# Reordered start of the PLE phase and third norm, ScalarE-seeded square sums, and shifted gate steps in the FFN opening and group loop

A Trainium2 kernel in raw Bass, reviewed for correctness before it was run.

## The reference

~~~python
import jax, jax.numpy as jnp
from jax import lax
import numpy as np
D_MODEL = 1024
BATCH = 1
SEQ = 1024
DEPTH = 1
D_PLE = 256
GLA_HEADS = 4
GLA_DK = 64
GLA_DV = 128
GLA_KEY = GLA_HEADS * GLA_DK
GLA_VAL = GLA_HEADS * GLA_DV
GLA_GATE_RANK = 16
GLA_GATE_NORM = 16.0
GLA_CHUNK = 64
POOL_WINDOWS = (2, 4, 8, 16)
POOL_GROUPS = len(POOL_WINDOWS)
POOL_WIDTH = D_MODEL - GLA_VAL
POOL_GC = POOL_WIDTH // POOL_GROUPS
D_MIX = GLA_VAL + POOL_WIDTH
D_IN = 2 * GLA_KEY + 2 * GLA_VAL + GLA_GATE_RANK + POOL_WIDTH
D_FF = ((8 * D_MODEL + 3 * 256 - 1) // (3 * 256)) * 256
EPS = 1e-6
kernel_name = "hybrid_gla_multiscale_pool_block"
def rmsnorm(x, g):
    xf = x.astype(jnp.float32)
    y = xf * lax.rsqrt(jnp.mean(xf * xf, axis=-1, keepdims=True) + EPS)
    return (y * g.astype(jnp.float32)).astype(x.dtype)
def gla_chunked(q, k, v, gk):
    B, T, H, DK = q.shape
    DV = v.shape[-1]
    C = GLA_CHUNK
    N = T // C
    def to_chunks(a):
        return a.astype(jnp.float32).reshape(B, N, C, H, a.shape[-1]).transpose(1, 0, 3, 2, 4)
    qc = to_chunks(q) * (DK ** -0.5)
    kc = to_chunks(k)
    vc = to_chunks(v)
    bc = jnp.cumsum(to_chunks(gk), axis=3)
    mask = jnp.tril(jnp.ones((C, C), dtype=bool))[:, :, None]
    def step(S, inp):
        qi, ki, vi, bi = inp
        diff = bi[:, :, :, None, :] - bi[:, :, None, :, :]
        decay = jnp.exp(jnp.where(mask, diff, -jnp.inf))
        attn = jnp.einsum('bhid,bhjd,bhijd->bhij', qi, ki, decay)
        o = jnp.einsum('bhij,bhjv->bhiv', attn, vi) + \
            jnp.einsum('bhid,bhdv->bhiv', qi * jnp.exp(bi), S)
        b_last = bi[:, :, -1, :]
        S = jnp.exp(b_last)[..., None] * S + jnp.einsum(
            'bhjd,bhjv->bhdv', ki * jnp.exp(b_last[:, :, None, :] - bi), vi)
        return S, o
    S0 = jnp.zeros((B, H, DK, DV), jnp.float32)
    _, o = lax.scan(step, S0, (qc, kc, vc, bc))
    return o.transpose(1, 0, 3, 2, 4).reshape(B, T, H, DV)
def multiscale_pool(u, w_pool, pool_scale):
    B, T, _ = u.shape
    uf = u.astype(jnp.float32).reshape(B, T, POOL_GROUPS, POOL_GC)
    cs = jnp.cumsum(uf, axis=1)
    t = jnp.arange(T)
    outs = []
    for gi, w in enumerate(POOL_WINDOWS):
        c = cs[:, :, gi]
        prev = jnp.pad(c, ((0, 0), (w, 0), (0, 0)))[:, :T]
        cnt = jnp.minimum(t + 1, w).astype(jnp.float32)[None, :, None]
        outs.append((c - prev) / cnt - uf[:, :, gi])
    pooled = jnp.stack(outs, axis=2)
    y = jnp.einsum('btgc,gcd->btgd', pooled, w_pool.astype(jnp.float32))
    y = y.reshape(B, T, POOL_WIDTH) * pool_scale.astype(jnp.float32)
    return y.astype(u.dtype)
def setup_inputs(seed: int = 0) -> dict:
    key = jax.random.key(seed)
    ks = jax.random.split(key, 20)
    f32 = jnp.float32
    def nrm(k, shape, fan_in):
        return jax.random.normal(k, shape, f32) * (fan_in ** -0.5)
    def gain(k, shape):
        return 1.0 + 0.02 * jax.random.normal(k, shape, f32)
    return {
        "x": jax.random.normal(ks[0], (BATCH, SEQ, D_MODEL), f32),
        "p": jax.random.normal(ks[1], (DEPTH, BATCH, SEQ, D_PLE), f32),
        "ln_mix": gain(ks[2], (DEPTH, D_MODEL)),
        "w_in": nrm(ks[3], (DEPTH, D_MODEL, D_IN), D_MODEL),
        "w_gate_lr": nrm(ks[4], (DEPTH, GLA_GATE_RANK, GLA_KEY), GLA_GATE_RANK),
        "b_gate": 0.1 * jax.random.normal(ks[5], (DEPTH, GLA_KEY), f32),
        "gla_norm": gain(ks[6], (DEPTH, GLA_DV)),
        "w_pool": nrm(ks[7], (DEPTH, POOL_GROUPS, POOL_GC, POOL_GC), POOL_GC),
        "pool_scale": gain(ks[8], (DEPTH, POOL_WIDTH)),
        "w_out": nrm(ks[9], (DEPTH, D_MIX, D_MODEL), D_MIX),
        "ln_ffn": gain(ks[10], (DEPTH, D_MODEL)),
        "w_ffn_gate": nrm(ks[11], (DEPTH, D_MODEL, D_FF), D_MODEL),
        "w_ffn_up": nrm(ks[12], (DEPTH, D_MODEL, D_FF), D_MODEL),
        "w_ffn_down": nrm(ks[13], (DEPTH, D_FF, D_MODEL), D_FF),
        "ln_ple": gain(ks[14], (DEPTH, D_MODEL)),
        "w_ple_gate": nrm(ks[15], (DEPTH, D_MODEL, D_MODEL), D_MODEL),
        "w_ple_proj": nrm(ks[16], (DEPTH, D_PLE, D_MODEL), D_PLE),
        "ln_final": gain(ks[17], (D_MODEL,)),
    }
def reference(x, p, ln_mix, w_in, w_gate_lr, b_gate, gla_norm, w_pool, pool_scale,
              w_out, ln_ffn, w_ffn_gate, w_ffn_up, w_ffn_down, ln_ple, w_ple_gate,
              w_ple_proj, ln_final):
    B, T, _ = x.shape
    splits = np.cumsum([GLA_KEY, GLA_KEY, GLA_VAL, GLA_VAL, GLA_GATE_RANK]).tolist()
    h = x
    for i in range(DEPTH):
        a = rmsnorm(h, ln_mix[i])
        z = a @ w_in[i]
        q, k, v, g_out, g_lr, u = jnp.split(z, splits, axis=-1)
        gk = jax.nn.log_sigmoid((g_lr @ w_gate_lr[i] + b_gate[i]).astype(jnp.float32)) / GLA_GATE_NORM
        o = gla_chunked(q.reshape(B, T, GLA_HEADS, GLA_DK),
                        k.reshape(B, T, GLA_HEADS, GLA_DK),
                        v.reshape(B, T, GLA_HEADS, GLA_DV),
                        gk.reshape(B, T, GLA_HEADS, GLA_DK))
        o = rmsnorm(o, gla_norm[i]).reshape(B, T, GLA_VAL).astype(h.dtype)
        o = o * jax.nn.silu(g_out)
        y_pool = multiscale_pool(u, w_pool[i], pool_scale[i])
        mix = jnp.concatenate([o, y_pool], axis=-1) @ w_out[i]
        h = h + mix
        f = rmsnorm(h, ln_ffn[i])
        h = h + (jax.nn.silu(f @ w_ffn_gate[i]) * (f @ w_ffn_up[i])) @ w_ffn_down[i]
        e = rmsnorm(h, ln_ple[i])
        h = h + jax.nn.sigmoid(e @ w_ple_gate[i]) * (p[i].astype(h.dtype) @ w_ple_proj[i])
    return rmsnorm(h, ln_final)
_drawn_inputs = setup_inputs
def setup_inputs(seed=0):
    import zlib
    import numpy as np
    out = dict(_drawn_inputs(seed))
    spreads = {}
    factors = {'ln_mix': 3.132,
     'b_gate': 3.434,
     'gla_norm': 66.372,
     'pool_scale': 59.291,
     'ln_ffn': 13.971,
     'ln_ple': 200.0,
     'ln_final': 23.755,
     'w_ple_gate': 24.136,
     'p': 8.0,
     'w_ple_proj': 8.0}
    for name, (base, spread) in spreads.items():
        noise = np.random.default_rng([zlib.crc32(name.encode()), seed]).standard_normal(out[name].shape)
        drawn = base * np.exp(spread * noise) if base else spread * noise
        out[name] = __import__('jax').numpy.asarray(drawn.astype(out[name].dtype))
    for name, factor in factors.items():
        out[name] = (out[name] * factor).astype(out[name].dtype)
    return out
~~~

## The kernel before

This version passed the check below.

Parts that the change does not touch are left out, as marked.

~~~python
from contextlib import ExitStack
import concourse.bass as bass
from concourse import mybir
F32 = mybir.dt.float32
F32R = mybir.dt.float32r
U32 = mybir.dt.uint32
ALU = mybir.AluOpType
ACT = mybir.ActivationFunctionType
P = 128
T = 1024
D = 1024
KT = D // P
TC = 512
NC = T // TC
C = 128
NCH = T // C
HEADS, DK, DV = 4, 64, 128
KEY, VAL = HEADS * DK, HEADS * DV
KP = KEY // P
RANK = 16
PLE = 256
FF = 2816
BW = 256
BT = BW // P
WINDOWS = (2, 4, 8, 16)
NG = len(WINDOWS)
HK = KT // 2
EW = HK * P
RING = 6
EPS = 1e-6
LEVELS = (64, 32, 16, 8, 4, 2, 1)
NEAR = len(LEVELS) - 1
GROUPS = FF // BW
KB = 1024
OFF_V, OFF_G, OFF_LR = 2 * KEY, 2 * KEY + VAL, 2 * KEY + 2 * VAL
OFF_U = OFF_LR + RANK
Z_Q, Z_K, Z_U, Z_G = 0, 2, 8, 12
BLOCKS_IN = [(OFF_LR, 1), (KEY, 2), (0, 2), (OFF_U, 2), (OFF_U + BW, 2), (OFF_V, 2), (OFF_V + BW, 2), (OFF_G, 2),
             (OFF_G + BW, 2)]
NB = len(BLOCKS_IN)
WARM = 12
LAST_ONES = 4
BLOCK_AT = [sum(KT * P * tiles for _, tiles in BLOCKS_IN[:b]) for b in range(NB + 1)]
Z_OF = {2: Z_Q, 3: Z_U, 4: Z_U + 2, 7: Z_G, 8: Z_G + 2}
FILLS_AFTER = {(2, 0): [("gate", n) for n in range(4)], (2, 3): [("dec", n) for n in range(4)]}
# ... lines 46 to 58 left out
NORM_FILLS = 2 * NC
FILL = {}
# ... lines 61 to 63 left out
F_MIX_END = NORM_FILLS + len(FILL)
def const_rows():
# ... lines 66 to 75 left out
    inv = np.tile(1.0 / np.arange(1, 17, dtype=np.float32), (P, 1))
    return np.ascontiguousarray(np.concatenate([ident, tri] + masks + [inv], axis=1))
def hybrid_block(nc, x_t, p_t, gains_in, w_in, w_gate_lr, b_gate, w_pool, w_out, w_ffn_gate, w_ffn_up,
                 w_ffn_down, w_ple_gate, w_ple_proj, consts, out):
    ctx = ExitStack()
    with ctx:
# ... lines 82 to 187 left out
        pb = [ctx.enter_context(nc.psum_tensor(f"pb{i}", [P, TC], F32)) for i in range(8)]
        def sem(name):
            return ctx.enter_context(nc.semaphore(name))
        class Ring:
            def __init__(self, name, first):
                self.filled, self.drained, self.first = sem(name + "_filled"), sem(name + "_drained"), first
            def bank(self, n):
                return pb[self.first + n % 4]
            def claim(self, n):
                if not isinstance(n, int) or n >= 4:
                    nc.tensor.wait_ge(self.drained, n - 3)
        def u_in(b):
            return 6 + 4 * (b - 2)
        U_OUT = u_in(NB)
        U_PLE = U_OUT + 16
        F_NORM1, F_NORM2 = 0, F_MIX_END
        F_DOWN = F_NORM2 + 3
        F_NORM3 = F_DOWN + 16 * GROUPS
        F_NORM4 = F_NORM3 + NORM_FILLS
        LAST_SUMS, LAST_ROW = (F_NORM4, F_NORM4 + 2, F_NORM4 + 4), (F_NORM4 + 1, F_NORM4 + 3, F_NORM4 + 5)
        LAST_AT = (0, 4, 6, 8)
        proj, aux = Ring("proj", 0), Ring("aux", 4)
        BANK_X, BANK_W, BANK_Y, BANK_V = (proj.bank(U_OUT + 12 + j) for j in range(4))
        SWAPPED = (BANK_X, BANK_V), (BANK_V, BANK_X)
        OPEN_X, OPEN_W, OPEN_V = (BANK_X, BANK_V), (BANK_W, aux.bank(F_NORM2 + 3)), BANK_Y
# ... lines 213 to 249 left out
        p_hi_done, p_lo_done, ple_sig, h_final, y_sq, y_sum, h_gained, y_first, y_second, y_first_pool, y_second_pool, y_mid, y_mid_pool, spread_copied = (
            sem("p_hi_done"), sem("p_lo_done"), sem("ple_sig"), sem("h_final"), sem("y_sq"), sem("y_sum"), sem("h_gained"),
            sem("y_first"), sem("y_second"), sem("y_first_pool"), sem("y_second_pool"), sem("y_mid"), sem("y_mid_pool"), sem("spread_copied"))
        block = ctx.enter_context(nc.Block())
        def in_tile(b, j):
            return (j % 2, j // 2) if b == NB - 1 else (j // 2, j % 2)
        def out_tile(n):
            return (n % 2, n // 2) if n < 4 else (n // NC, n % NC)
        OUT_AT = {out_tile(n): n for n in range(16)}
        def pair_order(n, half):
            return 4 * (n // 2) + 2 * half + n % 2
        PLE_TILES = 18
        def ple_tile(n):
            return (n // NC, n % NC) if n < 12 else (6 + n % 2, min((n - 12) // 2, 1))
        def ple_cols(n):
            return both(ple_tile(n)[1]) if n < 14 else slice(TC + (n - 14) // 2 * BW, TC + (n - 12) // 2 * BW)
        def ple_width(n):
            return TC if n < 14 else BW
        def both(c):
            return slice(c * TC, (c + 1) * TC)
        def slot_of(b):
            return b % 2, (b - 2) // 2
        KEY_PIECE = KT * BW // 4
# ... lines 273 to 276 left out
        OPENING = [(0, 0), (0, 1), (0, 2), (0, 3), (1, 0), (1, 1), (1, 2), (1, 3),
                   (0, 4), (0, 5), (0, 6), (1, 4), (1, 5), (1, 6)]
        OPEN_AT = {key: e for e, key in enumerate(OPENING)}
        D_FIRST = 14
        END = D_FIRST + 18 * (GROUPS - 1)
        N_PROD = 7 * 2 * GROUPS
        N_C = 4 * 2 * GROUPS
# ... lines 284 to 286 left out
        SOURCE = [a11, s1_at, a12, a12, a11, a22, a21]
        OPEN_SOURCE = [SOURCE, [up11[:], s1_at, up12[:], up12[:], up11[:], up22[:], up21[:]]]
# ... lines 289 to 299 left out
        def _(sp):
            def load(s, n, dst, src):
                if not (isinstance(n, int) and n == 0):
                    sp.wait_ge(w_lo_ready[s], n)
                sp.dma_start(dst, src).then_inc(w_landed[s], 16)
            def block_load(b):
                s, n = slot_of(b)
# ... lines 307 to 348 left out
            for b in range(NB + 2, NB + 4):
                block_load(b)
            def matrix_half(w, i, half, dst, landed, free):
                sp.wait_ge(*free)
                sp.dma_start(dst[:], w[i][:, half * HK * BW:(half + 1) * HK * BW].rearrange("p (k n) -> p k n", k=HK)
                             ).then_inc(landed, 16)
            def down_half(i, half, free):
                sp.wait_ge(*free)
                sp.dma_start(raw_d[:], w_ffn_down[i].rearrange("p (k n) -> p k n", k=BT)[:, :, half * (D // 2):(half + 1) * (D // 2)]
                             ).then_inc(d_landed, 16)
            matrix_half(w_ffn_gate, 0, 0, raw_a, a_landed, (w_lo_ready[1], 5))
            matrix_half(w_ffn_gate, 0, 1, raw_b, b_landed, (w_lo_ready[1], 5))
            def up_quarter(dst, half, right, landed):
                part = w_ffn_up[0][:, half * HK * BW:(half + 1) * HK * BW].rearrange("p (k n) -> p k n", k=HK)
                sp.dma_start(dst[:], part[:, :, right * P:(right + 1) * P]).then_inc(landed, 16)
# ... lines 364 to 406 left out
        def _(pool):
# ... lines 408 to 463 left out
            for b in range(NB + 1, NB + 4):
                block_lo(b)
            def entry_lo(first, q, src):
                pool.wait_ge(ent_hi, first + (q + 1))
                kts = src.shape[1]
                nc.gpsimd.tensor_tensor(r_lo[q % RING][:].rearrange("p (k n) -> p k n", k=kts), src,
                                        r_hi[q % RING][:].bitcast(F32).rearrange("p (k n) -> p k n", k=kts), ALU.subtract
                                        ).then_inc(ent_lo, 1)
            def matrix_lo(first, q, sums4, halves16, source=SOURCE, end=7):
                def lo(idx):
                    entry_lo(first, q + idx, source[idx])
                p11, _, p12, _, _, p22, p21 = source
                lo(0)
                pool.wait_ge(b_landed, halves16 + 16)
                nc.gpsimd.tensor_tensor(s1_at, p21, p22, ALU.add).then_inc(sum_done, 1)
                lo(1)
                lo(2)
                nc.gpsimd.tensor_tensor(p21, p11, p21, ALU.subtract).then_inc(sum_done, 1)
                pool.wait_ge(sum_done, sums4 + 2)
                nc.gpsimd.tensor_tensor(p11, s1_at, p11, ALU.subtract).then_inc(sum_done, 1)
                pool.wait_ge(sum_done, sums4 + 3)
                nc.gpsimd.tensor_tensor(p12, p12, p11, ALU.subtract).then_inc(sum_done, 1)
                for idx in range(3, end):
                    lo(idx)
# ... lines 488 to 491 left out
            def opening_sum(mat, nth):
# ... lines 493 to 495 left out
                if nth > 1:
                    pool.wait_ge(sum_done, 4 * mat + nth)
                nc.gpsimd.tensor_tensor(out, a, b, op).then_inc(sum_done, 1)
            opening_lo(0)
            pool.wait_ge(b_landed, 16)
# ... lines 501 to 522 left out
            def gate_lo(b):
                pool.wait_ge(g_hi_ready[b % 2], b // 2 + 1)
                nc.gpsimd.tensor_tensor(g_lo[b % 2][:], g_raw[b % 2][:], g_hi[b % 2][:].bitcast(F32), ALU.subtract
                                        ).then_inc(g_lo_ready[b % 2], 1)
            def proj_lo(b):
                pool.wait_ge(pp_hi_ready, b + 1)
                nc.gpsimd.tensor_tensor(pp_lo[:], pp_raw[:], pp_hi[:].bitcast(F32), ALU.subtract).then_inc(pp_lo_ready, 1)
            pool.wait_ge(gu_lo_ready, 2 * GROUPS)
            gate_lo(0)
            for n in range(16):
                if n == 2:
                    proj_lo(0)
                if n in (4, 6):
                    k = n // 2 - 2
                    pool.wait_ge(p_hi_done, k + 1)
                    nc.gpsimd.tensor_tensor(p_lo[:, k, :], p_raw[:, k, :], p_hi[:, k, :].bitcast(F32), ALU.subtract
                                            ).then_inc(p_lo_done, 1)
                total, sq = sums[:, both(n // KT)], squares[:, n % 2, :]
                pool.wait_ge(e_sq, n + 1)
                if n % KT == 0:
                    nc.gpsimd.tensor_copy(total, sq).then_inc(e_sum, 1)
                else:
                    pool.wait_ge(e_sum, n)
                    nc.gpsimd.tensor_tensor(total, total, sq, ALU.add).then_inc(e_sum, 1)
            for b in range(1, 4):
                gate_lo(b)
                proj_lo(b)
            pool.wait_ge(h_gained, 14)
            pool.wait_ge(spread_copied, 1)
            pool.wait_ge(y_sum, 16)
            for m in range(4, KT):
                nc.gpsimd.tensor_tensor(h[:, m, both(0)], h[:, m, both(0)], rms_all[:, both(0)], ALU.mult
# ... lines 555 to 558 left out
            for m in range(4, KT):
                nc.gpsimd.tensor_tensor(h[:, m, cols], h[:, m, cols], rms_all[:, cols], ALU.mult).then_inc(y_mid_pool, 1)
            pool.wait_ge(h_gained, PLE_TILES)
            pool.wait_ge(spread_copied, 3)
            cols = ple_cols(16)
            for m in range(6, KT):
                nc.gpsimd.tensor_tensor(h[:, m, cols], h[:, m, cols], rms_all[:, cols], ALU.mult).then_inc(y_second_pool, 1)
        @block.scalar
        def _(act):
            def hi_weights(s, n, size, used=None):
                act.wait_ge(w_landed[s], n * 16 + 16)
                if used is not None:
# ... lines 571 to 578 left out
            def root(norm, c):
                act.wait_ge(aux.drained, (F_NORM1, F_NORM2, F_NORM3)[norm] + 2 * c + 1)
                nc.scalar.activation(stat[:, 1, 4 * c:4 * c + 4], stat[:, 0, 4 * c:4 * c + 4], ACT.Sqrt
                                     ).then_inc(root_ready, 1)
            def hi_tile(m, c, gain, hi, hi_sem):
                nc.scalar.activation(hi[:, m, both(c)], h[:, m, both(c)], ACT.Copy,
                                     scale=gains[:, gain, m:m + 1]).then_inc(hi_sem, 1)
            def square(n, m, c, sq_sem, sum_sem):
                if n >= 2:
                    act.wait_ge(sum_sem, n - 1)
                nc.scalar.activation(squares[:, n % 2, :], h[:, m, both(c)], ACT.Square).then_inc(sq_sem, 1)
            act.wait_ge(ones_ready, 1)
            nc.scalar.activation(stat[:, 2, 0:1], ones[:, 0:1], ACT.Sqrt)
# ... lines 592 to 598 left out
            def square_x(n):
# ... lines 600 to 602 left out
                dst = squares[:, n % 2, :] if m else sums[:, both(c)]
                nc.scalar.activation(dst, h[:, m, both(c)], ACT.Square).then_inc(x_sq, 1)
            for n in range(KT):
                square_x(n)
# ... lines 607 to 685 left out
            def entry_hi(q, src, *waits):
                for w in waits:
                    act.wait_ge(*w)
                kts = src.shape[1]
                nc.scalar.copy(r_hi[q % RING][:].rearrange("p (k n) -> p k n", k=kts), src).then_inc(ent_hi, 1)
            def matrix_hi(q, idx, sums4, halves16, *waits):
                ready = [(a_landed, halves16 + 16), (sum_done, sums4 + 1), (b_landed, halves16 + 16), (sum_done, sums4 + 4),
                         (sum_done, sums4 + 3), (b_landed, halves16 + 16), (sum_done, sums4 + 2)][idx]
                entry_hi(q, SOURCE[idx], ready, *waits)
            def product_copy(idx, prods7, c4, up):
                if idx not in (0, 1, 4, 5):
                    return
                act.wait_ge(prod_done, prods7 + (idx + 1))
                if idx == 0:
                    act.wait_ge(c_done, c4)
                if idx == 5:
                    act.wait_ge(c_done, c4 + 1)
                x, v = SWAPPED[up]
                dst, bank = {0: (c_s1, x), 1: (c_s5, BANK_W), 4: (c_s2, x), 5: (c_s1, v)}[idx]
                nc.scalar.copy(dst[:], bank[:]).then_inc(copy_done, 1)
            def gate_act(g2, k):
                act.wait_ge(gate_scaled, g2 + (k + 1))
                nc.scalar.activation(gate_c[:, k, :], gate_c[:, k, :], ACT.Silu).then_inc(gate_silu, 1)
            def gu_high(g2, k, hi):
                act.wait_ge(gu_ready, g2 + (k + 1))
                nc.scalar.copy(hi[:, k, :], gate_c[:, k, :]).then_inc(gu_hi_ready, 1)
            def opening_hi(e, *waits):
# ... lines 713 to 715 left out
                ready = [first, (sum_done, 4 * mat + 1), third, (sum_done, 4 * mat + 4), (sum_done, 4 * mat + 3), sixth,
                         (sum_done, 4 * mat + 2)][idx]
                entry_hi(e, OPEN_SOURCE[mat][idx], ready, *waits)
            def opening_copy(p, dst, bank, *waits):
                act.wait_ge(prod_done, p + 1)
                for w in waits:
                    act.wait_ge(*w)
                nc.scalar.copy(dst[:], bank[:]).then_inc(copy_done, 1)
            def sum_high(hi, raw, k, nth):
                act.wait_ge(t_sum, 3 * k + nth)
# ... lines 726 to 767 left out
            opening_hi(12, (prod_done, 7))
            opening_hi(13, (prod_done, 8))
            opening_copy(8, c_s2, OPEN_X[0])
            def second_gate_hi(q):
                matrix_hi(D_FIRST + q, q, 8, 16, (prod_done, D_FIRST + q - 5))
            second_gate_hi(0)
            opening_copy(9, c_s1, OPEN_V, (c_done, 2))
            second_gate_hi(1)
            second_gate_hi(2)
            gate_act(0, 0)
            opening_copy(11, c_s2, OPEN_X[1], (c_done, 3))
            opening_copy(12, c_s1, OPEN_V, (c_done, 5))
            gate_act(0, 1)
            second_gate_hi(3)
            second_gate_hi(4)
            def ffn_steps(d, last=False):
                def released(q):
                    if q < 0:
                        return [(prod_done, d * 14 + 14), (aux.filled, d * 16 + F_DOWN)]
                    if q < 7:
# ... lines 788 to 800 left out
                    elif q < 18:
                        entry_hi(D_FIRST + q, down_piece(q - 16), (d_landed, d * 32 + 32), *released(q - 6))
                    elif not last:
                        matrix_hi(D_FIRST + q, q - 18, d * 8 + 16, d * 32 + 48, *released(q - 6))
                    elif q < 22:
                        entry_hi(D_FIRST + q, down_piece(q - 18), (d_landed, d * 32 + (48 if q < 20 else 64)), *released(q - 6))
                for k in range(18):
                    step_hi(k + 5)
                    if k == 0:
                        for tile in range(BT):
                            gu_high(d * 2, tile, gu_hi)
                    if k < 7:
                        product_copy(k, d * 14 + 14, d * 8 + 8, 0)
                    elif k < 9:
                        gate_act(d * 2 + 2, k - 7)
                    elif k < 16:
                        product_copy(k - 9, d * 14 + 21, d * 8 + 12, 1)
            with act.Fori(0, GROUPS - 2) as d:
                ffn_steps(d)
            ffn_steps(GROUPS - 2, last=True)
            def gate_high(b, *used):
                act.wait_ge(g_landed[b % 2], 16 * (b // 2) + 16)
                act.wait_ge(*used)
                nc.scalar.copy(g_hi[b % 2][:], g_raw[b % 2][:]).then_inc(g_hi_ready[b % 2], 1)
            def proj_high(b, *used):
                act.wait_ge(pp_landed, 16 * b + 16)
                act.wait_ge(*used)
                nc.scalar.copy(pp_hi[:], pp_raw[:]).then_inc(pp_hi_ready, 1)
            for tile in range(BT):
                gu_high(2 * GROUPS - 2, tile, end_hi)
            gate_high(0, prod_done, N_PROD)
            for n in range(16):
                if n == 2:
                    proj_high(0, ent_lo, END + 4)
                if n in (4, 6):
                    k = n // 2 - 2
                    act.wait_ge(p_landed, 16)
                    act.wait_ge(aux.filled, F_NORM3 - 16)
                    nc.scalar.copy(p_hi[:, k, :], p_raw[:, k, :]).then_inc(p_hi_done, 1)
                act.wait_ge(aux.drained, F_NORM3 - 16 + n + 1)
                hi_tile(n % KT, n // KT, 2, e_hi, e_hi_done)
                square(n, n % KT, n // KT, e_sq, e_sum)
            root(2, 0)
            gate_high(1, aux.filled, F_NORM3)
            root(2, 1)
            def last_root(part):
                first, end = LAST_AT[part:part + 2]
                act.wait_ge(aux.drained, F_NORM4 + part + 1)
                nc.scalar.activation(stat[:, 1, first:end], stat[:, 0, first:end], ACT.Sqrt).then_inc(root_ready, 1)
            def table(col, func):
                nc.scalar.activation(stat[:, 2, col:col + 1], ones[:, 0:1], func)
            def row_copy(part, cols):
                act.wait_ge(aux.filled, LAST_ROW[part] + 1)
                nc.scalar.copy(rms_all[:, cols], aux.bank(LAST_ROW[part])[:, 0:cols.stop - cols.start]).then_inc(spread_copied, 1)
            def sigmoid(n):
                act.wait_ge(proj.drained, U_PLE + pair_order(n, 0) + 1)
                part = ple_t[:, n % 2, 0:ple_width(n)]
                nc.scalar.activation(part, part, ACT.Sigmoid).then_inc(ple_sig, 1)
            def square_y(n):
                act.wait_ge(h_final, n + 1)
                if n >= 2:
                    act.wait_ge(y_sum, n - 1)
                nc.scalar.activation(squares[:, n % 2, 0:ple_width(n)], h[:, ple_tile(n)[0], ple_cols(n)], ACT.Square
                                     ).then_inc(y_sq, 1)
            def gain_y(n):
# ... lines 866 to 901 left out
            act.wait_ge(aux.filled, LAST_ROW[2] + 2)
            nc.scalar.copy(rms_all[:, ple_cols(16)], aux.bank(LAST_ROW[2] + 1)[:, 0:BW]).then_inc(spread_copied, 1)
        @block.vector
        def _(dve):
            V = nc.vector
            def norm_var(f0, c):
                f = f0 + 2 * c
                dve.wait_ge(aux.filled, f + 1)
                V.tensor_scalar(stat[:, 0, 4 * c:4 * c + 4], aux.bank(f)[:, 0:4], 1.0 / D, EPS, ALU.mult, ALU.add
                                ).then_inc(aux.drained, 1)
            def norm_diag(norm, c):
                dve.wait_ge(root_ready, 2 * norm + c + 1)
                r = stat[:, 3, 4 * c:4 * c + 4]
                V.reciprocal(r, stat[:, 1, 4 * c:4 * c + 4]).then_inc(recip_ready, 1)
                dve.wait_ge(recip_ready, 2 * norm + c + 1)
                V.tensor_tensor(sums[:, both(c)].rearrange("p (t c) -> p t c", c=P),
                                ident[:].unsqueeze(1).broadcast_to([P, 4, P]),
                                r.unsqueeze(2).broadcast_to([P, 4, P]), ALU.mult).then_inc(diag_ready, 1)
            def norm_take(f0, c):
                f = f0 + 2 * c + 1
                dve.wait_ge(aux.filled, f + 1)
# ... lines 923 to 934 left out
            def add_squares(n, m, c, sq_sem, sum_sem):
                dve.wait_ge(sq_sem, n + 1)
                if m == 0:
                    V.tensor_copy(sums[:, both(c)], squares[:, n % 2, :]).then_inc(sum_sem, 1)
                else:
                    dve.wait_ge(sum_sem, n)
                    V.tensor_tensor(sums[:, both(c)], sums[:, both(c)], squares[:, n % 2, :], ALU.add
                                    ).then_inc(sum_sem, 1)
            def add_x(n):
                m, c = n % KT, n // KT
                dve.wait_ge(x_sq, n + 1)
                if m > 1:
                    dve.wait_ge(x_sum, n - c - 1)
                V.tensor_tensor(sums[:, both(c)], sums[:, both(c)], squares[:, n % 2, :], ALU.add).then_inc(x_sum, 1)
            def query_low(p):
                dve.wait_ge(w_hi_ready[0], 1)
# ... lines 951 to 1226 left out
            def sum_low(n, raw, hi, lo, k):
                dve.wait_ge(t_hi, n + 1)
                V.tensor_tensor(lo[:, k, :], raw[:, k, :], hi[:, k, :].bitcast(F32), ALU.subtract
                                ).then_inc(t_lo, 1)
            def c_tile(dst, idx, prods7, c4, k, up=0):
                x = SWAPPED[up][0]
                bank, copied, need = {0: (BANK_Y, c_s1, 1), 1: (BANK_W, c_s2, 3), 2: (x, c_s5, 3), 3: (x, c_s1, 4)}[k]
                dve.wait_ge(prod_done, prods7 + idx)
                dve.wait_ge(copy_done, c4 + need)
                V.tensor_tensor(dst, copied[:], bank[:], ALU.add).then_inc(c_done, 1)
            def opening_tile(dst, mat, idx, copies, copied, bank):
                dve.wait_ge(prod_done, OPEN_AT[mat, idx] + 1)
                dve.wait_ge(copy_done, copies)
                V.tensor_tensor(dst, copied[:], bank[:], ALU.add).then_inc(c_done, 1)
            def gate_scale(g2, row):
                V.tensor_tensor(gate_c[:, row, :], gate_c[:, row, :], rms_all[:], ALU.mult).then_inc(gate_scaled, 1)
            def up_scale(g2, row, part=up_c):
# ... lines 1244 to 1248 left out
            def gate_row(g2, prods7, c4, row):
# ... lines 1250 to 1252 left out
                else:
                    c_tile(gate_c[:, 1, both(1)], 7, prods7, c4, 2)
                    c_tile(gate_c[:, 1, both(0)], 7, prods7, c4, 3)
                dve.wait_ge(c_done, c4 + (2 * row + 2))
                gate_scale(g2, row)
            def up_row(g2, prods7, c4, row):
# ... lines 1259 to 1261 left out
                else:
                    dve.wait_ge(gu_ready, g2 + 1)
                    c_tile(up_c[:, both(1)], 7, prods7, c4, 2, 1)
                    c_tile(up_c[:, both(0)], 7, prods7, c4, 3, 1)
                dve.wait_ge(c_done, c4 + (2 * row + 2))
                up_scale(g2, row)
            def gu_low(g2, k, hi, lo):
# ... lines 1269 to 1289 left out
            dve.wait_ge(recip_ready, 4)
            V.tensor_tensor(sums[:].rearrange("p (t c) -> p t c", c=P), ident[:].unsqueeze(1).broadcast_to([P, KT, P]),
                            stat[:, 3, :].unsqueeze(2).broadcast_to([P, KT, P]), ALU.mult).then_inc(diag_ready, 2)
            opening_tile(gate_c[:, 0, both(1)], 0, 4, 5, c_s2, OPEN_W[0])
            dve.wait_ge(ent_lo, D_FIRST)
            for c in range(NC):
                dve.wait_ge(aux.filled, F_NORM2 + 2 + c)
                V.tensor_copy(rms_all[:, both(c)], aux.bank(F_NORM2 + 1 + c)[:]).then_inc(aux.drained, 1)
            dve.wait_ge(aux.drained, F_DOWN)
            dve.wait_ge(c_done, 3)
            gate_scale(0, 0)
            opening_tile(gate_c[:, 1, both(1)], 0, 6, 5, c_s51, OPEN_X[0])
            opening_tile(gate_c[:, 1, both(0)], 0, 6, 6, c_s1, OPEN_X[0])
            dve.wait_ge(c_done, 5)
            gate_scale(0, 1)
            opening_tile(up_c[:, both(1)], 1, 4, 7, c_s2, OPEN_W[1])
            dve.wait_ge(c_done, 6)
            up_scale(0, 0, up_c)
            up_gate(0, 0, up_c)
            opening_tile(up_c0[:, both(1)], 1, 6, 7, c_s50, OPEN_X[1])
            opening_tile(up_c0[:, both(0)], 1, 6, 8, c_s1, OPEN_X[1])
            dve.wait_ge(c_done, 8)
            up_scale(0, 1, up_c0)
            up_gate(0, 1, up_c0)
# ... lines 1314 to 1331 left out
            with dve.Fori(0, GROUPS - 2) as d:
                ffn_group(d)
            ffn_group(GROUPS - 2, last=True)
            def e_low(n):
                lo_tile(n, n % KT, n // KT, 2, e_hi, e_lo, e_hi_done, e_lo_done)
            for n in range(16):
                ffn_add(GROUPS - 1, n, n % KT, n // KT)
                if n % 2:
                    e_low(n // 2)
            for n in range(KT, 16):
                e_low(n)
            norm_var(F_NORM3, 0)
            norm_diag(2, 0)
            norm_take(F_NORM3, 0)
            norm_var(F_NORM3, 1)
            dve.wait_ge(aux.drained, F_NORM3 + 3)
            def last_var(part):
                first, end = LAST_AT[part:part + 2]
                dve.wait_ge(aux.filled, LAST_SUMS[part] + 1)
                V.tensor_scalar(stat[:, 0, first:end], aux.bank(LAST_SUMS[part])[:, 0:end - first], 1.0 / D, EPS, ALU.mult, ALU.add
                                ).then_inc(aux.drained, 1)
            def last_recip(part):
                first, end = LAST_AT[part:part + 2]
                dve.wait_ge(root_ready, 7 + part)
                V.reciprocal(stat[:, 3, first:end], stat[:, 1, first:end]).then_inc(recip_ready, 1)
            def ple_scale(n):
                u = U_PLE + pair_order(n, 0)
                w = ple_width(n)
                dve.wait_ge(proj.filled, u + 1)
                V.tensor_tensor(ple_t[:, n % 2, 0:w], proj.bank(u)[:, 0:w], rms_all[:, ple_cols(n)], ALU.mult
                                ).then_inc(proj.drained, 1)
            def ple_add(n):
                m, cols, w = ple_tile(n)[0], ple_cols(n), ple_width(n)
                u = U_PLE + pair_order(n, 1)
                dve.wait_ge(proj.filled, u + 1)
                dve.wait_ge(ple_sig, n + 1)
                V.tensor_tensor(ple_t[:, n % 2, 0:w], ple_t[:, n % 2, 0:w], proj.bank(u)[:, 0:w], ALU.mult
                                ).then_inc(proj.drained, 1)
                dve.wait_ge(proj.drained, u + 1)
                V.tensor_tensor(h[:, m, cols], h[:, m, cols], ple_t[:, n % 2, 0:w], ALU.add).then_inc(h_final, 1)
            def add_last(n):
                cols = ple_cols(n)
                dve.wait_ge(y_sq, n + 1)
                dve.wait_ge(y_sum, n)
                V.tensor_tensor(sums[:, cols], sums[:, cols], squares[:, n % 2, 0:BW], ALU.add).then_inc(y_sum, 1)
            def normed(m, part, cols, done):
                V.tensor_tensor(h[:, m, cols], h[:, m, cols], aux.bank(LAST_ROW[part])[:, 0:cols.stop - cols.start], ALU.mult
                                ).then_inc(done, 1)
            for pair in range(7):
                ns = (2 * pair, 2 * pair + 1)
                for n in ns:
                    if n == 1:
                        norm_diag(2, 1)
                        norm_take(F_NORM3, 1)
                        dve.wait_ge(aux.drained, F_NORM3 + 4)
                    ple_scale(n)
                for n in ns:
                    ple_add(n)
                for n in ns:
                    add_squares(n, *ple_tile(n), y_sq, y_sum)
            ple_scale(14)
            last_var(0)
            last_recip(0)
            ple_scale(15)
            ple_add(14)
            ple_add(15)
            dve.wait_ge(spread_copied, 1)
# ... lines 1399 to 1420 left out
            dve.wait_ge(aux.filled, LAST_ROW[2] + 1)
            dve.wait_ge(h_gained, PLE_TILES)
            for m in range(6):
                normed(m, 2, ple_cols(16), y_second)
        @block.tensor
        def _(pe):
            M = nc.tensor.matmul
            def split3(bank, w_h, w_l, x_h, x_l, start, stop):
                M(bank, w_h, x_h, start=start, stop=False)
                M(bank, w_h, x_l, start=False, stop=False)
                return M(bank, w_l, x_h, start=False, stop=stop)
            def unit(n, w_h, w_l, tiles, m, x_h, x_l, c, kts=KT, ready=None):
                wh = w_h[:, 0:kts * tiles * P].rearrange("p (k n) -> p k n", k=kts)
                wl = w_l[:, 0:kts * tiles * P].rearrange("p (k n) -> p k n", k=kts)
# ... lines 1435 to 1442 left out
            def v_unit(n, s, j):
# ... lines 1444 to 1448 left out
                i.then_inc(proj.filled, 1)
            def token_sums(f0, c, ready):
                f = f0 + 2 * c
                pe.wait_ge(*ready)
                aux.claim(f)
                for t in range(4):
                    i = M(aux.bank(f)[:, t:t + 1], sums[:, (4 * c + t) * P:(4 * c + t + 1) * P], ones[:, 0:1],
                          start=True, stop=True)
                i.then_inc(aux.filled, 1)
            def spread_rms(f0, norm, c):
                pe.wait_ge(diag_ready, 2 * norm + c + 1)
                f = f0 + 2 * c + 1
                aux.claim(f)
                M(aux.bank(f)[:], ones[:], sums[:, both(c)], start=True, stop=True).then_inc(aux.filled, 1)
            def fill(kind, n):
                f = FILL[kind, n]
# ... lines 1465 to 1613 left out
            for b in range(4):
                s, n = slot_of(NB + b)
                pe.wait_ge(w_lo_ready[s], n + 1)
                for j in range(4):
# ... lines 1618 to 1621 left out
                    if b == 0:
                        fills_after(NB, j)
            def product(idx, q, lo_wait, waits, bank, x_h, x_l, start, ready=None):
                pe.wait_ge(ent_lo, lo_wait)
                for w in waits:
                    pe.wait_ge(*w)
                wh, wl = weights(q)
                for k in range(HK):
                    if ready is not None:
                        pe.wait_ge(*ready(k))
                    M(bank[:], wh[:, k, :], x_h[:, k, :], start=start and k == 0, stop=False, skip_group_check=True)
                    M(bank[:], wh[:, k, :], x_l[:, k, :], start=False, stop=False, skip_group_check=True)
# ... lines 1634 to 1669 left out
            def down_unit(d, q, n, m, c, g_h, g_l):
# ... lines 1671 to 1676 left out
                i.then_inc(aux.filled, 1)
            def down_half(d, half):
                for j in (2 * half, 2 * half + 1):
                    q = D_FIRST + 7 + 7 * half + j
# ... lines 1681 to 1691 left out
            for n in range(16):
# ... lines 1693 to 1695 left out
                down_unit(GROUPS - 1, END + m // 2, n, m, c, end_hi, end_lo)
            pe.wait_ge(c_done, N_C)
            def last_sums(part):
                first, end = LAST_AT[part:part + 2]
# ... lines 1700 to 1705 left out
            def last_row(part, f):
# ... lines 1707 to 1711 left out
                i.then_inc(aux.filled, 1)
            def first_part(k):
                if k == 1:
                    pe.wait_ge(y_sum, 14)
                    last_sums(0)
            def middle_part(k):
                if k == 1:
                    pe.wait_ge(y_sum, 16)
                    last_sums(1)
            for pair in range(PLE_TILES // 2):
                b, ns = min(pair // 2, 3), (2 * pair, 2 * pair + 1)
                s = b % 2
                pe.wait_ge(g_lo_ready[s], b // 2 + 1)
                for n in ns:
                    m = ple_tile(n)[0]
                    u = U_PLE + pair_order(n, 0)
                    proj.claim(u)
                    ready = None
                    if n < 2:
                        ready = lambda k: pe.wait_ge(e_lo_done, KT * n + k + 1)
                    if n == 15:
                        ready = first_part
                    if n == 17:
                        ready = middle_part
                    unit(u, g_hi[s], g_lo[s], BT, m % 2, e_hi, e_lo, ple_cols(n), ready=ready)
                    if n == 0:
                        token_sums(F_NORM3, 0, (e_sum, 8))
                    if n == 1:
                        spread_rms(F_NORM3, 2, 0)
                        token_sums(F_NORM3, 1, (e_sum, 16))
                    if n == 15:
                        aux.claim(LAST_ROW[0])
                        last_row(0, LAST_ROW[0])
                pe.wait_ge(pp_lo_ready, b + 1)
                if pair == 0:
                    pe.wait_ge(p_lo_done, PLE // P)
                for n in ns:
                    m = ple_tile(n)[0]
                    u = U_PLE + pair_order(n, 1)
                    proj.claim(u)
                    unit(u, pp_hi, pp_lo, BT, m % 2, p_hi, p_lo, ple_cols(n), kts=PLE // P)
                if pair == 0:
                    spread_rms(F_NORM3, 2, 1)
            aux.claim(LAST_ROW[1])
            last_row(1, LAST_ROW[1])
            pe.wait_ge(y_first, 4)
            pe.wait_ge(spread_copied, 1)
            for _ in range(LAST_ONES):
                M(aux.bank(LAST_ROW[2])[:, 0:P], ones[:], ones[:], start=True, stop=True)
            pe.wait_ge(aux.drained, F_NORM4 + 1)
            pe.wait_ge(y_sum, 17)
            pe.wait_ge(y_sq, PLE_TILES)
            for tile in range(6, 8):
                M(aux.bank(LAST_SUMS[2])[:, tile - 6:tile - 5], sums[:, tile * P:(tile + 1) * P], ones[:, 0:1], start=True, stop=False)
# ... lines 1766 to 1771 left out
_INS = ['x_t', 'p_t', 'gains_in', 'w_in', 'w_gate_lr', 'b_gate', 'w_pool', 'w_out', 'w_ffn_gate', 'w_ffn_up', 'w_ffn_down',
        'w_ple_gate', 'w_ple_proj', 'consts']
_OUTS = [((KT, P, T), 'float32')]
# ... lines 1775 to 1796 left out
def kernel(**inputs):
# ... lines 1798 to 1804 left out
    for name in _INS:
        a = _np.ascontiguousarray(given[name])
        arrays[f"in_{name}_dram"] = a
        args.append(nc.dram_tensor(f"in_{name}_dram", a.shape, _mybir.dt.from_np(a.dtype), kind="ExternalInput").ap())
    for i, (shape, dtype) in enumerate(_OUTS):
        dt = _mybir.dt.from_np(_np.dtype(dtype))
        args.append(nc.dram_tensor(f"out_{i}_dram", shape, dt, kind="ExternalOutput").ap())
# ... lines 1812 to 1816 left out
~~~

## The change

The change shortens the stretch between the FFN and the PLE phase. PE runs the first pair as gate 0, proj 0, proj 1, gate 1, and emits the two spread matmuls inside later gate units, so it does not idle while the third norm's statistics travel through ScalarE and VectorE. ScalarE writes the first square of each token half straight into `sums`, which saves two GpSimd copies. In the FFN, one opening copy and the second `gu_high` change place so that product evacuation is not held behind gate work.

~~~diff
--- before.py
+++ after.py
@@ -255,10 +255,11 @@
             return (j % 2, j // 2) if b == NB - 1 else (j // 2, j % 2)
         def out_tile(n):
             return (n % 2, n // 2) if n < 4 else (n // NC, n % NC)
         OUT_AT = {out_tile(n): n for n in range(16)}
-        def pair_order(n, half):
-            return 4 * (n // 2) + 2 * half + n % 2
+        FIRST_FILLED, FIRST_DRAINED = ((0, 3), (1, 2)), ((0, 2), (1, 3))
+        def pair_order(n, half, first=FIRST_FILLED):
+            return first[half][n] if n < 2 else 4 * (n // 2) + 2 * half + n % 2
         PLE_TILES = 18
         def ple_tile(n):
             return (n // NC, n % NC) if n < 12 else (6 + n % 2, min((n - 12) // 2, 1))
         def ple_cols(n):
@@ -537,13 +538,12 @@
                     pool.wait_ge(p_hi_done, k + 1)
                     nc.gpsimd.tensor_tensor(p_lo[:, k, :], p_raw[:, k, :], p_hi[:, k, :].bitcast(F32), ALU.subtract
                                             ).then_inc(p_lo_done, 1)
                 total, sq = sums[:, both(n // KT)], squares[:, n % 2, :]
-                pool.wait_ge(e_sq, n + 1)
-                if n % KT == 0:
-                    nc.gpsimd.tensor_copy(total, sq).then_inc(e_sum, 1)
-                else:
-                    pool.wait_ge(e_sum, n)
+                if n % KT:
+                    pool.wait_ge(e_sq, n + 1)
+                    if n % KT > 1:
+                        pool.wait_ge(e_sum, n - n // KT - 1)
                     nc.gpsimd.tensor_tensor(total, total, sq, ALU.add).then_inc(e_sum, 1)
             for b in range(1, 4):
                 gate_lo(b)
                 proj_lo(b)
@@ -773,10 +773,10 @@
             second_gate_hi(0)
             opening_copy(9, c_s1, OPEN_V, (c_done, 2))
             second_gate_hi(1)
             second_gate_hi(2)
+            opening_copy(11, c_s2, OPEN_X[1], (c_done, 3))
             gate_act(0, 0)
-            opening_copy(11, c_s2, OPEN_X[1], (c_done, 3))
             opening_copy(12, c_s1, OPEN_V, (c_done, 5))
             gate_act(0, 1)
             second_gate_hi(3)
             second_gate_hi(4)
@@ -806,12 +806,13 @@
                         entry_hi(D_FIRST + q, down_piece(q - 18), (d_landed, d * 32 + (48 if q < 20 else 64)), *released(q - 6))
                 for k in range(18):
                     step_hi(k + 5)
                     if k == 0:
-                        for tile in range(BT):
-                            gu_high(d * 2, tile, gu_hi)
+                        gu_high(d * 2, 0, gu_hi)
                     if k < 7:
                         product_copy(k, d * 14 + 14, d * 8 + 8, 0)
+                        if k == 1:
+                            gu_high(d * 2, 1, gu_hi)
                     elif k < 9:
                         gate_act(d * 2 + 2, k - 7)
                     elif k < 16:
                         product_copy(k - 9, d * 14 + 21, d * 8 + 12, 1)
@@ -827,8 +828,16 @@
                 act.wait_ge(*used)
                 nc.scalar.copy(pp_hi[:], pp_raw[:]).then_inc(pp_hi_ready, 1)
             for tile in range(BT):
                 gu_high(2 * GROUPS - 2, tile, end_hi)
+            def square_e(n):
+                m, c = n % KT, n // KT
+                if m > 2:
+                    act.wait_ge(e_sum, n - c - 2)
+                elif c and m == 1:
+                    act.wait_ge(e_sum, KT - 1)
+                dst = squares[:, n % 2, :] if m else sums[:, both(c)]
+                nc.scalar.activation(dst, h[:, m, both(c)], ACT.Square).then_inc(e_sq, 1)
             gate_high(0, prod_done, N_PROD)
             for n in range(16):
                 if n == 2:
                     proj_high(0, ent_lo, END + 4)
@@ -838,9 +847,9 @@
                     act.wait_ge(aux.filled, F_NORM3 - 16)
                     nc.scalar.copy(p_hi[:, k, :], p_raw[:, k, :]).then_inc(p_hi_done, 1)
                 act.wait_ge(aux.drained, F_NORM3 - 16 + n + 1)
                 hi_tile(n % KT, n // KT, 2, e_hi, e_hi_done)
-                square(n, n % KT, n // KT, e_sq, e_sum)
+                square_e(n)
             root(2, 0)
             gate_high(1, aux.filled, F_NORM3)
             root(2, 1)
             def last_root(part):
@@ -852,9 +861,9 @@
             def row_copy(part, cols):
                 act.wait_ge(aux.filled, LAST_ROW[part] + 1)
                 nc.scalar.copy(rms_all[:, cols], aux.bank(LAST_ROW[part])[:, 0:cols.stop - cols.start]).then_inc(spread_copied, 1)
             def sigmoid(n):
-                act.wait_ge(proj.drained, U_PLE + pair_order(n, 0) + 1)
+                act.wait_ge(proj.drained, U_PLE + pair_order(n, 0, FIRST_DRAINED) + 1)
                 part = ple_t[:, n % 2, 0:ple_width(n)]
                 nc.scalar.activation(part, part, ACT.Sigmoid).then_inc(ple_sig, 1)
             def square_y(n):
                 act.wait_ge(h_final, n + 1)
@@ -1295,13 +1304,12 @@
             for c in range(NC):
                 dve.wait_ge(aux.filled, F_NORM2 + 2 + c)
                 V.tensor_copy(rms_all[:, both(c)], aux.bank(F_NORM2 + 1 + c)[:]).then_inc(aux.drained, 1)
             dve.wait_ge(aux.drained, F_DOWN)
-            dve.wait_ge(c_done, 3)
-            gate_scale(0, 0)
             opening_tile(gate_c[:, 1, both(1)], 0, 6, 5, c_s51, OPEN_X[0])
             opening_tile(gate_c[:, 1, both(0)], 0, 6, 6, c_s1, OPEN_X[0])
             dve.wait_ge(c_done, 5)
+            gate_scale(0, 0)
             gate_scale(0, 1)
             opening_tile(up_c[:, both(1)], 1, 4, 7, c_s2, OPEN_W[1])
             dve.wait_ge(c_done, 6)
             up_scale(0, 0, up_c)
@@ -1337,15 +1345,17 @@
             for n in range(16):
                 ffn_add(GROUPS - 1, n, n % KT, n // KT)
                 if n % 2:
                     e_low(n // 2)
-            for n in range(KT, 16):
+            for n in range(KT, KT + 5):
                 e_low(n)
             norm_var(F_NORM3, 0)
+            e_low(KT + 5)
             norm_diag(2, 0)
+            e_low(KT + 6)
+            e_low(KT + 7)
             norm_take(F_NORM3, 0)
-            norm_var(F_NORM3, 1)
-            dve.wait_ge(aux.drained, F_NORM3 + 3)
+            dve.wait_ge(aux.drained, F_NORM3 + 2)
             def last_var(part):
                 first, end = LAST_AT[part:part + 2]
                 dve.wait_ge(aux.filled, LAST_SUMS[part] + 1)
                 V.tensor_scalar(stat[:, 0, first:end], aux.bank(LAST_SUMS[part])[:, 0:end - first], 1.0 / D, EPS, ALU.mult, ALU.add
@@ -1366,9 +1376,9 @@
                 dve.wait_ge(proj.filled, u + 1)
                 dve.wait_ge(ple_sig, n + 1)
                 V.tensor_tensor(ple_t[:, n % 2, 0:w], ple_t[:, n % 2, 0:w], proj.bank(u)[:, 0:w], ALU.mult
                                 ).then_inc(proj.drained, 1)
-                dve.wait_ge(proj.drained, u + 1)
+                dve.wait_ge(proj.drained, U_PLE + pair_order(n, 1, FIRST_DRAINED) + 1)
                 V.tensor_tensor(h[:, m, cols], h[:, m, cols], ple_t[:, n % 2, 0:w], ALU.add).then_inc(h_final, 1)
             def add_last(n):
                 cols = ple_cols(n)
                 dve.wait_ge(y_sq, n + 1)
@@ -1378,16 +1388,22 @@
                 V.tensor_tensor(h[:, m, cols], h[:, m, cols], aux.bank(LAST_ROW[part])[:, 0:cols.stop - cols.start], ALU.mult
                                 ).then_inc(done, 1)
             for pair in range(7):
                 ns = (2 * pair, 2 * pair + 1)
-                for n in ns:
-                    if n == 1:
-                        norm_diag(2, 1)
-                        norm_take(F_NORM3, 1)
-                        dve.wait_ge(aux.drained, F_NORM3 + 4)
-                    ple_scale(n)
-                for n in ns:
-                    ple_add(n)
+                if pair == 0:
+                    ple_scale(0)
+                    norm_var(F_NORM3, 1)
+                    norm_diag(2, 1)
+                    norm_take(F_NORM3, 1)
+                    dve.wait_ge(aux.drained, F_NORM3 + 4)
+                    ple_add(0)
+                    ple_scale(1)
+                    ple_add(1)
+                else:
+                    for n in ns:
+                        ple_scale(n)
+                    for n in ns:
+                        ple_add(n)
                 for n in ns:
                     add_squares(n, *ple_tile(n), y_sq, y_sum)
             ple_scale(14)
             last_var(0)
@@ -1717,42 +1733,49 @@
             def middle_part(k):
                 if k == 1:
                     pe.wait_ge(y_sum, 16)
                     last_sums(1)
-            for pair in range(PLE_TILES // 2):
+            def second_low(k):
+                pe.wait_ge(e_lo_done, KT + k + 1)
+                if k == 4:
+                    spread_rms(F_NORM3, 2, 0)
+            def second_spread(k):
+                if k == 4:
+                    spread_rms(F_NORM3, 2, 1)
+            inside = {0: lambda k: pe.wait_ge(e_lo_done, k + 1), 1: second_low, 2: second_spread, 15: first_part, 17: middle_part}
+            def gate_unit(n):
+                s = min(n // 4, 3) % 2
+                m = ple_tile(n)[0]
+                u = U_PLE + pair_order(n, 0)
+                proj.claim(u)
+                unit(u, g_hi[s], g_lo[s], BT, m % 2, e_hi, e_lo, ple_cols(n), ready=inside.get(n))
+            def proj_unit(n):
+                m = ple_tile(n)[0]
+                u = U_PLE + pair_order(n, 1)
+                proj.claim(u)
+                unit(u, pp_hi, pp_lo, BT, m % 2, p_hi, p_lo, ple_cols(n), kts=PLE // P)
+            pe.wait_ge(g_lo_ready[0], 1)
+            gate_unit(0)
+            token_sums(F_NORM3, 0, (e_sum, KT - 1))
+            pe.wait_ge(pp_lo_ready, 1)
+            pe.wait_ge(p_lo_done, PLE // P)
+            proj_unit(0)
+            proj_unit(1)
+            gate_unit(1)
+            token_sums(F_NORM3, 1, (e_sum, 2 * KT - 2))
+            for pair in range(1, PLE_TILES // 2):
                 b, ns = min(pair // 2, 3), (2 * pair, 2 * pair + 1)
-                s = b % 2
-                pe.wait_ge(g_lo_ready[s], b // 2 + 1)
+                pe.wait_ge(g_lo_ready[b % 2], b // 2 + 1)
                 for n in ns:
-                    m = ple_tile(n)[0]
-                    u = U_PLE + pair_order(n, 0)
-                    proj.claim(u)
-                    ready = None
-                    if n < 2:
-                        ready = lambda k: pe.wait_ge(e_lo_done, KT * n + k + 1)
-                    if n == 15:
-                        ready = first_part
-                    if n == 17:
-                        ready = middle_part
-                    unit(u, g_hi[s], g_lo[s], BT, m % 2, e_hi, e_lo, ple_cols(n), ready=ready)
-                    if n == 0:
-                        token_sums(F_NORM3, 0, (e_sum, 8))
-                    if n == 1:
-                        spread_rms(F_NORM3, 2, 0)
-                        token_sums(F_NORM3, 1, (e_sum, 16))
+                    gate_unit(n)
                     if n == 15:
                         aux.claim(LAST_ROW[0])
                         last_row(0, LAST_ROW[0])
                 pe.wait_ge(pp_lo_ready, b + 1)
-                if pair == 0:
-                    pe.wait_ge(p_lo_done, PLE // P)
+                if pair == 1:
+                    pe.wait_ge(proj.drained, U_PLE + 4)
                 for n in ns:
-                    m = ple_tile(n)[0]
-                    u = U_PLE + pair_order(n, 1)
-                    proj.claim(u)
-                    unit(u, pp_hi, pp_lo, BT, m % 2, p_hi, p_lo, ple_cols(n), kts=PLE // P)
-                if pair == 0:
-                    spread_rms(F_NORM3, 2, 1)
+                    proj_unit(n)
             aux.claim(LAST_ROW[1])
             last_row(1, LAST_ROW[1])
             pe.wait_ge(y_first, 4)
             pe.wait_ge(spread_copied, 1)
~~~

## The check

The check is the build for the chip, then a run in the instruction-level simulator with its race detector on. The run must end, and the outputs must be finite and agree with the reference within bounds. The ways it can end:

A. it passes
B. a data race: two accesses to the same memory (SBUF, PSUM or DRAM) that nothing orders, a PSUM bank conflict among them
C. a semaphore race: a wait that different increments can meet, or an increment or clear that is not ordered with a wait and can change what the wait sees
D. deadlock or hang: instructions wait on each other for ever, whether the build finds the cycle, the simulator stops, or the run times out
E. NaN or inf turns up in an output or on the way
F. wrong values: finite, but they differ from the reference by more than the check allows
G. a read of memory that was never written or still holds another tile's data, or an access out of bounds
H. the build refuses the kernel: no space, an operand or instruction that the hardware rules do not allow, or a check of the builder such as low-precision accumulation
I. the chip stops the program with an error

## The review, before the run

**PLE ring order (`proj`).** PE fills gate 0, proj 0, proj 1, gate 1 at offsets 0, 1, 2, 3, which matches `FIRST_FILLED`. VectorE drains gate 0, proj 0, gate 1, proj 1, which matches `FIRST_DRAINED`.
- Bank lookups and `proj.filled` waits use the fill order. `sigmoid` (drained 1 and 3) and the wait inside `ple_add` (drained 2 and 4) use the drain order.
- Reuse of the banks: gate 2 needs bank 0, and its claim waits for U_PLE+1, which is `ple_scale(0)`. Gate 3 needs bank 1 and claims U_PLE+2, which is `ple_add(0)`.
- Proj 2 takes the bank of proj 1, which is drained fourth, while its claim waits only for U_PLE+3. The new `pe.wait_ge(proj.drained, U_PLE + 4)` closes that gap. Proj 3 claims U_PLE+4, which is more than it needs.
- From n = 2 on, both orders coincide again.

**Deadlock around norm 3.**
- VectorE runs `e_low` to 12 (`e_lo_done` = 13) and then `norm_var(F_NORM3, 0)`. That needs `token_sums` after gate unit 0, which needs only `e_lo_done` 8 and `e_sum` 7.
- Gate unit 1 at k = 4 needs `e_lo_done` 13 and `diag_ready` 5. `norm_diag(2, 0)` supplies the latter after `root(2, 0)`, so the last two `e_low` calls are not needed first.
- `spread_rms(F_NORM3, 2, 1)` sits in gate unit 2, whose claim needs `ple_scale(0)`. VectorE runs that before `norm_var(F_NORM3, 1)`.
- `root(2, 1)` precedes every sigmoid and needs `aux.drained` F_NORM3+3, which the second `norm_var` gives. No cycle is left.
- The aux fills still occur in the order +0, +1, +2, +3, and each claim is below what is already drained.

**`e_sum`, `squares`, `sums`.** Increments are now 7 per half and 14 in all.
- PE waits for `KT - 1` and `2 * KT - 2`. Add n is increment n - c.
- ScalarE reusing a square slot needs add n-2, that is n-c-2, which is the wait for m > 2. At n = 9 it waits for 7, which covers slot 1 (add 7), and n = 10 then has add 6 covered.
- GpSimd waits for n-c-1 before adding to its own previous total: 8 at n = 10 and 13 at n = 15. Both are right.
- GpSimd's wait for `e_sq` n+1 at m = 1 covers the square in `sums` as well.
- ScalarE's first write to `sums` follows an `aux.drained` value above F_DOWN, so the norm-2 spreads have been read.
- `square_y(0)` follows `h_final`, which follows `norm_take(F_NORM3, 1)` and hence all 14 adds.

**`rms_all`.** `ple_scale(0)` needs only half 0 and waits for F_NORM3+2. `ple_scale(1)` comes after the wait for F_NORM3+4.

**FFN opening.**
- The order of copies and tiles is unchanged, so `copy_done` and `c_done` keep their numbering.
- `opening_copy(11)` needs product 11 and `c_done` 3, neither of which waits for a gate activation.
- `gate_scale(0, 0)` now sits behind tiles 4 and 5. They need product 10 and copies 5 and 6, all issued before `gate_act(0, 0)`.
- `dve.wait_ge(c_done, 5)` covers both rows, and the wait for `aux.drained` F_DOWN still guards `rms_all`.

**FFN loop.**
- `gu_high(d * 2, 1, gu_hi)` now follows the copy of product 1. In the code shown, nothing makes products 0 and 1 of the next gate wait on `gu_low` of row 1.
- The old down units' reads of `gu_hi` are still covered by `aux.filled` in `released`.
- `product_copy(0)` waits for `c_done` d*8+8, so `c_s1`, `c_s5` and the banks are free.

**Interleaved matmuls.** The spreads write aux banks inside a proj accumulation group. `first_part` already did the same, and start flags clear only their own bank. The Trainium skill's PSUM page says `first_mm` clears one bank over the written quadrants.

**Least trust.** `gu_high` of row 1 used to order ScalarE's `step_hi(6)` and its first product copies behind `gu_ready` 2, the last use of `up_c0`. That order is gone. If `up_c0` shares memory with a buffer refilled on the strength of those steps, a race appears. The layout and the loads are not shown. A hidden wait for `e_sum` 16 would also hang, but every use shown was adjusted.

Chances: A 0.85, B 0.05, C 0.01, D 0.05, E 0.005, F 0.02, G 0.005, H 0.005, I 0.005.

Forecast: A

## The result

The version passed the check. It also gave the right result on a Trainium2 chip.

## An earlier try

An earlier version of this change read memory that it had not written, or went out of bounds:

~~~text
RuntimeError: Attempt to read data for sbuf tensor sums_157 (id: 114) accessed memory that's potentially conflicting with
  - gate_c_158 (line 85, 
~~~

From that version to this one:

~~~diff
--- before.py
+++ after.py
@@ -827,20 +827,20 @@
                 act.wait_ge(pp_landed, 16 * b + 16)
                 act.wait_ge(*used)
                 nc.scalar.copy(pp_hi[:], pp_raw[:]).then_inc(pp_hi_ready, 1)
             for tile in range(BT):
                 gu_high(2 * GROUPS - 2, tile, end_hi)
             def square_e(n):
                 m, c = n % KT, n // KT
                 if m > 2:
                     act.wait_ge(e_sum, n - c - 2)
-                elif c and m:
-                    act.wait_ge(e_sum, KT - 3 + m)
+                elif c and m == 1:
+                    act.wait_ge(e_sum, KT - 1)
                 dst = squares[:, n % 2, :] if m else sums[:, both(c)]
                 nc.scalar.activation(dst, h[:, m, both(c)], ACT.Square).then_inc(e_sq, 1)
             gate_high(0, prod_done, N_PROD)
             for n in range(16):
                 if n == 2:
                     proj_high(0, ent_lo, END + 4)
                 if n in (4, 6):
                     k = n // 2 - 2
                     act.wait_ge(p_landed, 16)
@@ -1294,25 +1294,25 @@
                 sum_low(HK + k, t4_raw, t4_hi, t4_lo, k)
             for k in range(HK):
                 sum_low(2 * HK + k, t3_raw, t3_hi, t3_lo, k)
             dve.wait_ge(root_ready, 4)
             V.reciprocal(stat[:, 3, :], stat[:, 1, :]).then_inc(recip_ready, 2)
             dve.wait_ge(recip_ready, 4)
             V.tensor_tensor(sums[:].rearrange("p (t c) -> p t c", c=P), ident[:].unsqueeze(1).broadcast_to([P, KT, P]),
                             stat[:, 3, :].unsqueeze(2).broadcast_to([P, KT, P]), ALU.mult).then_inc(diag_ready, 2)
             opening_tile(gate_c[:, 0, both(1)], 0, 4, 5, c_s2, OPEN_W[0])
-            opening_tile(gate_c[:, 1, both(1)], 0, 6, 5, c_s51, OPEN_X[0])
-            opening_tile(gate_c[:, 1, both(0)], 0, 6, 6, c_s1, OPEN_X[0])
             dve.wait_ge(ent_lo, D_FIRST)
             for c in range(NC):
                 dve.wait_ge(aux.filled, F_NORM2 + 2 + c)
                 V.tensor_copy(rms_all[:, both(c)], aux.bank(F_NORM2 + 1 + c)[:]).then_inc(aux.drained, 1)
             dve.wait_ge(aux.drained, F_DOWN)
+            opening_tile(gate_c[:, 1, both(1)], 0, 6, 5, c_s51, OPEN_X[0])
+            opening_tile(gate_c[:, 1, both(0)], 0, 6, 6, c_s1, OPEN_X[0])
             dve.wait_ge(c_done, 5)
             gate_scale(0, 0)
             gate_scale(0, 1)
             opening_tile(up_c[:, both(1)], 1, 4, 7, c_s2, OPEN_W[1])
             dve.wait_ge(c_done, 6)
             up_scale(0, 0, up_c)
             up_gate(0, 0, up_c)
             opening_tile(up_c0[:, both(1)], 1, 6, 7, c_s50, OPEN_X[1])
             opening_tile(up_c0[:, both(0)], 1, 6, 8, c_s1, OPEN_X[1])
~~~

## Which parts matter

Each of these was run through the same check:

- the change without its part at lines 831 to 856 (from `gate_high(0, prod_done, N_PROD)`) of the kernel before: read memory that it had not written, or went out of bounds ("RuntimeError: Attempt to read data for sbuf tensor sums_157 (id: 114) accessed memory that's potentially conflicting with /   - gate_c_158 (line 85, ")
- the change without its part at lines 1341 to 1370 (from `for n in range(KT, 16):`) of the kernel before: failed with a data race ("RaceCondition: Single-core race (core 0) / WRITE(stat_147) without proper synchronization with prior op READ(stat_147) which is Activation instruction #533, but this WRITE is only synchronized with Activation instructions through #531. / Prior Instruction I-1465 : ACT Activation wait:S[aux_drained]>=252 out=[dt.float32@stat_147_set+12:[[32, 128], [1, 4]]] in=[dt.float32@stat_147_set+4:[[32, 128], [1, 4]], 0, 1, 0] func=ActivationFunctionType.Sqrt  update:S[root_ready]++1")
- the change without its part at lines 1382 to 1754 (from `for n in ns:`) of the kernel before: deadlocked ("DeadlockException: Deadlock detected! / simulate(): machine quiescent with 23 timeline(s) still parked — deadlock: /   core 0 I-1465: parked on SemWait { wait: SyncWait { sync_type: semaphore, id: 103, ant_name: Some("aux_drained"), wait_mode: sem_ge_imm, wait_value: Some(252), wait_reg: None }, receive_overhead_ns: 8 }")

## Why

The change moves several linked counts and orders together, and each of them holds.

**`sums` shares bytes with `gate_c`.** The earlier try stopped on a read of `sums_157` whose bytes were "potentially conflicting with" `gate_c_158`. It wrote the two `gate_c[:, 1, ...]` opening tiles before VectorE's wait `dve.wait_ge(aux.filled, F_NORM2 + 2 + c)`. That wait shows that PE's spread matmuls have read the diagonals in `sums`. The final version writes row 1 after the two `rms_all` copies, as the kernel before did. Row 0 is written earlier in both passing versions, so the overlap appears to lie in row 1. The layout lines are left out, so this part is inferred.

**ScalarE seeds `sums`.** `dst = squares[:, n % 2, :] if m else sums[:, both(c)]` makes `sums` owner of its bytes again before GpSimd adds. Leaving out lines 831 to 856 restores `square`, which writes only `squares`. The new GpSimd code has no copy at m = 0, so its first add would read `sums` bytes that `gate_c` last held. The run gave that error.

**`e_sum` counts.** There are 7 adds per half, and add n is increment n - c. At n = 9 ScalarE reuses slot 1, last used at n = 7, so it needs 7. The final line waits for `KT - 1` = 7. The earlier try waited for `KT - 3 + m` = 6, which leaves add 7 free to read while slot 1 is overwritten. That is a race by count. The error shown for that try is the other one, so this slip was not run by itself.

**One `norm_var(F_NORM3, 1)`.** Its place moved from before the PLE loop into pair 0.
- Without lines 1341 to 1370 the old call stays and the new one is added. The second write to `stat[:, 0, 4:8]` then has no order against the Sqrt that reads `stat` at +4 and writes +12. These are the operands of `root(2, 1)`, and the race detector reported this pair.
- Without lines 1382 to 1754 neither call remains. On ScalarE, `root(2, 1)` follows `root(2, 0)` and precedes every sigmoid; it waits for `aux_drained` 252. On VectorE, the old pair 0 runs `ple_scale(0)` and then `norm_diag(2, 1)`, which waits for that root. The drain that would release ScalarE is missing, so VectorE, behind it, waits on ScalarE. The old PE code, after gate unit 1, also waits for `e_sum` 16, while only 14 increments exist. The tool names the ScalarE wait.

**Fill order and drain order.** PE fills gate 0, proj 0, proj 1, gate 1; VectorE drains gate 0, proj 0, gate 1, proj 1. With fill numbers, `sigmoid(1)` would wait for U_PLE + 4, the drain of `ple_add(1)`, which itself waits for that sigmoid: a deadlock (not run alone). Proj 2 reuses proj 1's bank, whose drain is fourth, while its claim waits only for U_PLE + 3. `pe.wait_ge(proj.drained, U_PLE + 4)` closes this.

**Spreads inside gate units.** `second_low` at k = 4 needs `e_lo_done` 13, and `e_low` up to 12 precedes `norm_var(F_NORM3, 0)`. The second spread sits in gate unit 2, whose claim needs `ple_scale(0)`. VectorE runs that before `norm_take(F_NORM3, 1)`; the reverse order would deadlock (not run).

**Not settled.** The parts left out each cover several edits, so no single line is isolated. The `gu_high` move in the group loop and the `gate_act` move were not run separately. What frees `gate_c` before ScalarE's first seed of `sums` lies partly in lines left out; only the clean run shows that it is ordered.

## On a chip

The version was run on a Trainium2 and gave the right result. The comparison of values on the chip matters here because of the PSUM accumulate bits: the Trainium skill's "PSUM — Partial Sum Buffer" page says that a start which clears another group's bits gives wrong numbers and no error. One right run does not show every timing between the engines; nothing shown tests more on the chip.

## The review in hindsight

The forecast of a pass was right. Three steps decided it: counting the `proj` ring once in fill order and once in drain order, with the fourth drain covered by `U_PLE + 4`; tracing norm 3 across PE, ScalarE and VectorE; and recounting `e_sum` as 14, with the wait of 7 at n = 9 covering add 7. Two of the runs with parts left out failed over the wiring of norm 3 and the other over the seed of `sums`, and the review's remark that a wait for `e_sum` 16 would hang fits the third of them.

One real flaw: it treated `sums` as a private buffer. It closed the new ScalarE write with "so the norm-2 spreads have been read", but `sums` shares bytes with `gate_c`, which is in use all through the FFN. It likewise noted that "The order of copies and tiles is unchanged" only for the sake of the counters. It did not note that the two row 1 tiles still come after the `rms_all` copies, which keeps `gate_c` row 1 off `sums` until the spreads are read.

The layout lines are left out, so the overlap could not be read from the code. The review did suspect shared memory, but placed the doubt on `up_c0`.

## What to carry to other kernels

When a producer or a drain moves across a wait, check which memory that wait also protects: two tensors can share bytes, and a wait on a matmul's completion may be the only order between them. When a first-term copy is dropped, recount every wait on that semaphore and find who now writes the accumulator first. When two engines pass one ring in different orders, number the fills and the drains separately, and check each bank's reuse against the drain that really frees it.
